# A change to a kernel

A Trainium2 kernel in raw Bass. Each change is traced through the code before it is run; then its result is given, and at the end why.

## The inputs

From the reference program:

~~~python
D_MODEL = 1024
BATCH = 1
SEQ = 256
DEPTH = 2
N_HEADS = 8
N_KV_HEADS = 2
HEAD_DIM = 64
ATTN_WIDTH = N_HEADS * HEAD_DIM
KV_WIDTH = N_KV_HEADS * HEAD_DIM
WINDOW = 128
BLOCK = 128
ROPE_DIM = HEAD_DIM // 4
ROPE_THETA = 500000.0
CONV_WIDTH = D_MODEL - ATTN_WIDTH
CONV_K = 3
MIX_WIDTH = ATTN_WIDTH + CONV_WIDTH
IN_WIDTH = ATTN_WIDTH + 2 * KV_WIDTH + 3 * CONV_WIDTH
SPLITS = (ATTN_WIDTH, ATTN_WIDTH + KV_WIDTH, ATTN_WIDTH + 2 * KV_WIDTH,
          ATTN_WIDTH + 2 * KV_WIDTH + CONV_WIDTH, ATTN_WIDTH + 2 * KV_WIDTH + 2 * CONV_WIDTH)
N_EXPERT_GROUPS = 4
EXPERTS_PER_GROUP = 8
N_EXPERTS = N_EXPERT_GROUPS * EXPERTS_PER_GROUP
TOP_K = 2
D_EXPERT = 512
MOE_BLOCK = 256
EPS = 1e-6
NEG_INF = -1e30
HEAD_DIM_2 = 128
ATTN_WIDTH_2 = N_HEADS * HEAD_DIM_2
IDX_HEADS = 16
IDX_DIM = 64
TOPK_MAX = 256
Q_BLOCK = 128
D_RNN = 1408
RNN_BLOCKS = 16
RNN_BLOCK_DIM = D_RNN // RNN_BLOCKS
CONV_WIDTH_2 = 4
LRU_C = 8.0
ROPE_THETA_2 = 10000.0
NORM_EPS = 1e-6
def setup_inputs(seed=0):
    out = dict(first_inputs(seed))
    for name, value in second_inputs(seed + 1).items():
        if name != "x":
            out[name + "_2"] = value
    return out
def setup_inputs(seed=0):
    import zlib
    import numpy as np
    out = dict(_drawn_inputs(seed))
    spreads = {}
    factors = {'attn_sink': 8.0,
     'norm_conv_out': 3.192,
     'b_router_group': 6.436,
     'b_router_expert': 4.127,
     'norm_g_2': 2.76,
     'conv_b_2': 3.291,
     'b_rg_2': 8.0,
     'b_ig_2': 8.0,
     'final_g_2': 2.78}
    for name, (base, spread) in spreads.items():
        noise = np.random.default_rng([zlib.crc32(name.encode()), seed]).standard_normal(out[name].shape)
        drawn = base * np.exp(spread * noise) if base else spread * noise
        out[name] = __import__('jax').numpy.asarray(drawn.astype(out[name].dtype))
    for name, factor in factors.items():
        out[name] = (out[name] * factor).astype(out[name].dtype)
    return out
~~~

## The kernel

This version passes the check below. Parts that the changes do not touch are left out, as marked.

~~~python
from contextlib import ExitStack
import numpy as np
import concourse.bass as bass
from concourse import mybir
F32 = mybir.dt.float32
F32R = mybir.dt.float32r
I32 = mybir.dt.int32
BF16 = mybir.dt.bfloat16
ALU = mybir.AluOpType
ACT = mybir.ActivationFunctionType
AX = mybir.AxisListType
P = 128
SEQ = 256
NT = SEQ // P
D = 1024
KD = D // P
# ... lines 17 to 20 left out
HEADS = 8
# ... lines 22 to 34 left out
ROUTER_W = GROUPS + NE
# ... lines 36 to 40 left out
RT = RNN // P
# ... lines 42 to 58 left out
CHUNKS = 4
# ... lines 60 to 76 left out
NROPE1 = NT * (HEADS + KVH) * ROT1
INV2 = HD2 // 2 + ID // 2
TWO_PI_PARTS = (6.28125, 0.0019340515136718750, 1.2556659146999e-6)
# ... lines 80 to 85 stand in the diff
    for layer in range(DEPTH):
        names += [("hT", 2 * layer, j) for j in range(2 * NT)]
        names += [("q", layer, t) for t in range(NT)]
# ... lines 89 to 100 left out
        names += [("hT", 2 * layer + 1, j) for j in range(4)]
        names += [("logits", layer, 0), ("rank", layer, 0)]
    for layer in range(DEPTH):
        names += [("hT", SECOND + layer, 0), ("hT", SECOND + layer, 1)]
        names += [("rope", layer, 0), ("hT", SECOND + layer, 2), ("hT", SECOND + layer, 3), ("rope", layer, 1)]
        for c in range(2, 14, 2):
            names += [("rope", layer, c), ("rope", layer, c + 1), ("ropeT", layer, c - 2), ("ropeT", layer, c - 1)]
        names += [("ropeT", layer, 12), ("ropeT", layer, 13)]
        names += [("xr", layer, j) for j in range(RT)]
        names += [("v", layer, j) for j in range(2)]
# ... lines 111 to 124 stand in the diff
    return {name: n for n, name in enumerate(names)}
BY_CHUNK = [(k, t) for k in range(KD) for t in range(NT)]
# ... lines 127 to 143 left out
    def settle(self):
        if self.last is not None:
            self.eng.wait_ge(*self.last)
def program(nc, x_in, cols_in, rows_in, rope1_in, gains_in, router_in, w_in, w_out, w_gate, w_up, w_down,
            positions, w_in2, w_lru, w_oa, w_or, w_o, out):
    with ExitStack() as ctx:
        def sem(name):
            return ctx.enter_context(nc.semaphore(name))
        ring = ctx.enter_context(nc.sbuf_tensor("ring", [P, RING2, SLOT_F], F32))
        x = ctx.enter_context(nc.sbuf_tensor("x", [P, NT, D], F32))
        with nc.sbuf_tensor("h", [P, NT, D], F32) as h:
            pass
        h_others = ctx.enter_context(nc.sbuf_tensor("h_others", [P, 2, NT, D], BF16))
        with nc.sbuf_tensor("hT", [P, KD, SEQ], F32) as hT:
# ... lines 158 to 162 left out
        before = ctx.enter_context(nc.sbuf_tensor("before", [P, P], F32))
# ... lines 164 to 166 left out
        rows = ctx.enter_context(nc.sbuf_tensor("rows", [P, DEPTH * (ROUTER_W + HEADS) + INV2], F32))
# ... lines 168 to 176 left out
        stat = ctx.enter_context(nc.sbuf_tensor("stat", [P, 64], F32))
# ... lines 178 to 182 left out
        with nc.sbuf_tensor("work", [P, WORK], F32) as work:
            pass
        top = {}
        def carve(phase, *shape):
            n = int(np.prod(shape))
            at = top.get(phase, 0)
            top[phase] = at + n
            assert top[phase] <= WORK, (phase, top[phase])
            v = work[:, at:at + n]
            if len(shape) == 2:
                v = v.rearrange("p (a b) -> p a b", a=shape[0])
            if len(shape) == 3:
                v = v.rearrange("p (a b c) -> p a b c", a=shape[0], b=shape[1])
            return v
        window = carve("keep1", NT, SEQ)
        cos1 = carve("keep1", NROPE1)
        sin1 = carve("keep1", NROPE1)
        w_router = carve("keep1", KD, ROUTER_W)
        router_gain = carve("keep1", KD)
        top["mix1"] = top["moe"] = top["keep1"]
        qkv = carve("mix1", NT, QW + 2 * KVW)
        top["mix1"] += -top["mix1"] % 8
        at_yT_lo = top["mix1"]
        carve("mix1", KD, SEQ)
        sq = carve("mix1", KD, SEQ)
        s1 = carve("mix1", 2, NT, SEQ)
        pT1 = carve("mix1", 2, NT, SEQ)
        qT1 = carve("mix1", HEADS // 2, SEQ)
        kT1 = carve("mix1", 2, SEQ)
        assert top["mix1"] >= WORK - 2 * SLOT_F
        yc = carve("mix1", 4, SEQ)
        yc_t = carve("mix1", SEQ)
        cu = carve("mix1", 4, SEQ + 2)
        kswap = carve("mix1", NT, KVW)
        assert top["mix1"] <= WORK - SLOT_F
        top["mix1"] = WORK - SLOT_F
        gc = carve("mix1", 4, SEQ)
        rt1 = carve("mix1", 4, NROPE1)
        xg = carve("moe", KD, 2 * SLOTS)
        pick = carve("moe", 2, NT, 2 * SLOTS)
        pair_gates = carve("moe", 2, NT, 2)
        hid = carve("moe", DE)
        hidT = carve("moe", FE * P)
        top["moe"] += -top["moe"] % 8
        at_comb = top["moe"]
        carve("moe", 2, SEQ)
        at_parts = top["moe"]
        carve("moe", NT, D // 2)
        at_pick_b = top["moe"]
        carve("moe", 2, NT, SLOTS)
        h_rest = hT[:].rearrange("p a b -> p (a b)").rearrange("p (a b) -> p a b", a=NT)
        slot_gate = stat[:, 56:57]
# ... lines 235 to 243 left out
        xr = carve("b2", RT, SEQ + TAPS2 - 1)
        top["b2"] += -top["b2"] % 8
        at_xc = top["b2"]
        xc = carve("b2", RT, SEQ)
        ra = carve("b2", RT, SEQ)
        at_ui = top["b2"]
        ui = carve("b2", RT, SEQ)
        qT = carve("b2", HEADS, SEQ)
        at_kT = top["b2"]
        kT = carve("b2", HEADS, SEQ)
        roped_at = top["b2"]
        roped = carve("b2", 4, 512)
        bias2 = carve("b2", 3 * P)
        iw = carve("b2", NT, IH)
        top["idx"] = roped_at
# ... lines 259 to 265 stand in the diff
        merged = xc.rearrange("p a b -> p (a b)")[:, 0:KD * SEQ].rearrange("p (a b) -> p a b", a=KD)
        ra_words, ui_words = (z.rearrange("p a b -> p (a b)") for z in (ra, ui))
# ... lines 268 to 272 left out
        def over_work(*parts, kind=F32R):
            got, over = [], 0
            with ExitStack() as once:
                for name, at, *shape in parts:
                    if at > over:
                        once.enter_context(nc.sbuf_tensor(f"below_{name}", [P, at - over], F32))
# ... lines 279 to 289 left out
        ctx.enter_context(nc.sbuf_tensor("under_work", [P, WORK], F32))
        with nc.sbuf_tensor("ring_tail", [P, RING - RING2, SLOT_F], F32) as ring_tail:
# ... lines 292 to 307 left out
        own_dve = sem("dve_steps")
# ... lines 309 to 349 left out
        topk_done = sem("topk_done")
        kept_ready = sem("kept_ready")
        rnn_gated = sem("rnn_gated")
        root_ready = sem("root_ready")
        hidden_ready = sem("hidden_ready")
        relu_ready = sem("relu_ready")
        negmax2 = sem("negmax2")
        exps2 = sem("exps2")
# ... lines 358 to 369 left out
        def bank(name):
            return banks[TILE[name] % BANKS]
# ... lines 372 to 377 left out
        def emptied(eng, name):
            eng.wait_ge(psum_read[TILE[name] % BANKS], uses(name))
        def col(layer, name, k, rows_=slice(0, P)):
# ... lines 381 to 468 left out
        QXR, QV, QGR, QGA, QPAIR = 5, 8, 10, 13, 15
# ... lines 470 to 673 left out
        def _(act):
# ... lines 675 to 681 left out
            def copy_hT(stage, *tiles):
                for j in tiles:
                    full(act, ("hT", stage, j))
                    act.copy(hT_part(j), bank(("hT", stage, j))[:].rearrange("p (a b) -> p a b", b=P)
                             ).then_inc(psum_read[TILE[("hT", stage, j)] % BANKS], 1)
# ... lines 687 to 692 left out
            def second_block_tables():
                act.wait_ge(consts_loaded, 48)
                act.wait_ge(lam_in, 1)
                act.activation(lam_t[:, 1], lam_t[:, 0], ACT.Exp, scale=-1.0).then_inc(lam_exp, 1)
# ... lines 697 to 699 left out
            for layer in range(DEPTH):
# ... lines 701 to 706 left out
                def round_hT(j):
                    full(act, ("hT", 2 * layer, j))
                    act.copy(hT_hi[:, 4 * (j % 2):4 * (j % 2) + 4, j // 2 * P:(j // 2 + 1) * P],
                             bank(("hT", 2 * layer, j))[:].rearrange("p (a b) -> p a b", b=P)).then_inc(x_hi1, 1)
# ... lines 711 to 744 left out
                def exponentials(hh):
                    act.wait_ge(negmax, layer * HEADS + hh + 1)
                    st = stat[:, 16 + 8 * (hh % 2):24 + 8 * (hh % 2)]
                    for qb in range(NT):
                        S(act.activation(s1[:, hh % 2, qb], s1[:, hh % 2, qb], ACT.Exp, bias=st[:, 2 + qb:3 + qb],
                                         accum_out=st[:, 4 + qb:5 + qb]))
                    S(act.activation(st[:, 6:8], st[:, 2:4], ACT.Exp,
                                     bias=rows[:, SINK0 + layer * HEADS + hh:SINK0 + layer * HEADS + hh + 1]), exps)
# ... lines 753 to 795 left out
                act.activation(small[:, 3, :, 0:GROUPS], small[:, 2, :, 0:GROUPS], ACT.Exp).then_inc(route_exp_out, 1)
                act.wait_ge(route_exp_in, 2 * layer + 2)
                act.activation(stat[:, 40:42], stat[:, 38:40], ACT.Exp).then_inc(route_exp_out, 1)
# ... lines 799 to 803 left out
                def turn(i, first):
# ... lines 805 to 810 left out
                    for p in range(4):
# ... lines 812 to 823 left out
                        for side in range(2):
                            m = m0 + T_GU + side
                            up, gate = (slice(0, 64), slice(64, P)) if side == 0 else (slice(64, P), slice(0, 64))
# ... lines 827 to 844 left out
            def square_rest(layer, t):
                emptied(act, ("out2", layer, 2 + t))
                S(act.activation(h[:, t, 512:], x[:, t, 512:], ACT.Square, accum_out=stat[:, t:t + 1]), sumsq_ready)
# ... lines 848 to 850 left out
            for layer in range(DEPTH):
# ... lines 852 to 860 left out
                for j in range(4):
                    emptied(act, ("hT", stage, j))
                act.copy(hT_hi, hT[:]).then_inc(hT_hi_ready, 1)
# ... lines 864 to 870 left out
                def empty_ropeT(c):
                    name = ("ropeT", layer, c)
                    if c < 12:
                        dst = (qT, kT, iqT)[c // 4]
# ... lines 875 to 899 left out
                def relu_dots(*js):
                    for j in js:
# ... lines 902 to 909 left out
                round_weights(QV + 1, CHUNKS, KD)
                relu_dots(6, 7, 8, 9)
# ... lines 912 to 917 stand in the diff
                for j in range(RT):
                    emptied(act, ("xr", layer, j))
                for part, js in enumerate((range(0, 5), range(5, 8), range(8, RT))):
                    for j in js:
                        full(act, ("gates", layer, j))
                        S(act.activation(ra[:, j], bank(("gates", layer, j))[:, 0:SEQ], ACT.Sigmoid,
                                         bias=col(layer, "b_rg", j)))
                        empty(("gates", layer, j), ui[:, j], bank(("gates", layer, j))[:, SEQ:2 * SEQ], ACT.Sigmoid,
                              bias=col(layer, "b_ig", j))
                    S.settle()
                    if part == 2:
                        round_weights(QGR, CHUNKS, KD)
                    for j in js:
                        S(act.activation(tanh_a[:, j], ra[:, j], ACT.Tanh, scale=decay[:, layer, j:j + 1]))
                    S.settle()
# ... lines 933 to 938 stand in the diff
                def silu_gates(j):
                    if j >= 8:
                        act.wait_ge(rnn_gated, RT * layer + j - 7)
                    elif j == 4:
                        act.wait_ge(topk_done, layer + 1)
                    empty(("gr", layer, j), gate_words[:, j % 8], bank(("gr", layer, j))[:, 0:SEQ], ACT.Silu)
                round_weights(QGR + 1, CHUNKS, KD)
                for j in range(4):
                    silu_gates(j)
                round_weights(QGR + 2, 0, CHUNKS)
                for j in range(4, 8):
                    silu_gates(j)
                round_weights(QGR + 2, CHUNKS, KD)
                def round_gate(hh, half):
                    w = arrive2(act, layer, PGA + hh // 4)
# ... lines 954 to 965 stand in the diff
                        g = chunk(layer, q, c)
                        chunk_left(act, g - CHUNKS)
                        src = chunk_words(words, q, c)
                        act.copy(w_hi[:, g % CHUNKS, 0:src.shape[1]], src).then_inc(chunk_hi, 1)
                def round_hidden(part):
                    act.wait_ge(rnn_gated, RT * (layer + 1))
                    dst, src = ((ui_hi_rest[:], ui[:, KD:]), (act_hi[:, 0:CHUNKS], ui[:, 0:CHUNKS]),
# ... lines 973 to 999 stand in the diff
                round_hidden(2)
                def round_merged(k):
# ... lines 1002 to 1004 left out
                emptied(act, ("ga", layer, HEADS - 1))
# ... lines 1006 to 1010 left out
                for pair in range(PAIRS):
                    nm, j0 = ("mb", 2 * pair) if pair < 4 else ("ma", 2 * pair - 8)
                    round_words(QPAIR + 2 * pair + 2, 1 if pair == 0 else 0, CHUNKS)
                    for j in (j0, j0 + 1):
# ... lines 1015 to 1021 stand in the diff
                            act.wait_ge(attn_gated, 2 * layer + half + 1)
                            act.copy(gated[:, 0, 4 * half:4 * half + 4], qT[:, 4 * half:4 * half + 4]).then_inc(gated_hi, 1)
# ... lines 1024 to 1028 left out
                    else:
                        round_words(QO, CHUNKS)
                        round_words(QO + 1, 0, CHUNKS)
                        for t in range(NT):
                            emptied(act, ("out2", layer, t))
                            S(act.activation(h[:, t, 0:512], x[:, t, 0:512], ACT.Square, accum_out=stat[:, 8 + t:9 + t]),
# ... lines 1035 to 1039 left out
        def _(dve):
            S = Steps(dve, own_dve)
            def mean_square(stage, t):
                dve.wait_ge(sumsq_ready, NT * stage + t + 1)
                dve.tensor_scalar(stat[:, 2 + t:3 + t], stat[:, t:t + 1], 1.0 / D, EPS, ALU.mult, ALU.add
# ... lines 1045 to 1047 left out
            def scale_rows(stage, t, dst=h, k0=0, k1=KD):
# ... lines 1049 to 1057 left out
                S(dve.scalar_tensor_tensor(out=into, in0=of, scalar=stat[:, 4 + t:5 + t], in1=by,
# ... lines 1059 to 1063 left out
            def last_hT(stage):
                name = ("hT", stage, 3)
# ... lines 1066 to 1076 left out
            def second_block_tables():
# ... lines 1078 to 1090 left out
                for part in TWO_PI_PARTS:
                    S.settle()
                    S(dve.scalar_tensor_tensor(out=ang[:], in0=cos2[:], scalar=-part, in1=ang[:],
# ... lines 1094 to 1129 left out
            def first_mixer(layer):
                stage = 2 * layer
                for j in range(4):
                    if layer == 0 and j == 2:
                        rest_of_chunks(layer, range(1))
                    name, part = ("hT", stage, j), (slice(4 * (j % 2), 4 * (j % 2) + 4), slice(j // 2 * P, (j // 2 + 1) * P))
                    dve.wait_ge(x_hi1, 4 * layer + j + 1)
                    dve.tensor_tensor(hT_lo[:, part[0], part[1]], bank(name)[:].rearrange("p (a b) -> p a b", b=P),
                                      hT_hi[:, part[0], part[1]], ALU.subtract).then_inc(psum_read[TILE[name] % BANKS], 1)
# ... lines 1139 to 1175 left out
                def logits(hh):
                    name = ("S1", layer, hh)
                    st = stat[:, 16 + 8 * (hh % 2):24 + 8 * (hh % 2)]
                    full(dve, name)
                    if hh >= 2:
                        full(dve, ("PT1", layer, hh - 2))
                    S.marks(dve.scalar_tensor_tensor(out=s1[:, hh % 2], in0=bank(name)[:].rearrange("p (a b) -> p a b", a=2),
                                                     scalar=HD1 ** -0.5, in1=window, op0=ALU.mult, op1=ALU.add),
                            psum_read[TILE[name] % BANKS], uses(name))
                    S.settle()
                    S(dve.tensor_reduce(st[:, 0:2], s1[:, hh % 2], AX.X, ALU.max))
                    S.settle()
                    S(dve.tensor_scalar(st[:, 2:4], st[:, 0:2], sink[:, hh:hh + 1], -1.0, ALU.max, ALU.mult), negmax)
                def weights(hh):
                    st = stat[:, 16 + 8 * (hh % 2):24 + 8 * (hh % 2)]
                    dve.wait_ge(exps, layer * HEADS + hh + 1)
                    S(dve.tensor_tensor(st[:, 4:6], st[:, 4:6], st[:, 6:8], ALU.add))
                    S.settle()
                    S(dve.reciprocal(st[:, 4:6], st[:, 4:6]))
                    S.settle()
                    for qb in range(NT):
                        S(dve.tensor_scalar(s1[:, hh % 2, qb], s1[:, hh % 2, qb], st[:, 4 + qb:5 + qb], None, ALU.mult),
                          probs if qb == NT - 1 else None)
# ... lines 1199 to 1255 left out
                for i in range(8):
                    hf, t, part = OUT1[i]
# ... lines 1258 to 1278 left out
            def router(layer):
# ... lines 1280 to 1286 left out
                bias = rows[:, layer * ROUTER_W:(layer + 1) * ROUTER_W]
# ... lines 1288 to 1338 left out
            def gates(layer):
# ... lines 1340 to 1452 left out
            def second(layer):
# ... lines 1454 to 1460 left out
                dve.tensor_tensor(hT_lo, hT[:], hT_hi, ALU.subtract).then_inc(hT_lo_ready, 1)
                for c in range(14):
# ... lines 1463 to 1484 left out
                    if c >= 12:
                        S.settle()
                        S(dve.tensor_copy(roped[:, c % 4, ID:2 * ID], roped[:, c % 4, 0:ID]), roped2)
                for j0 in range(0, RT, 4):
# ... lines 1489 to 1497 left out
                    for tap in range(1, TAPS2):
                        S.settle()
                        for j in piece_js:
                            name = ("xr", layer, j)
                            acc = bank(name)[:, 0:SEQ]
                            ins = dve.scalar_tensor_tensor(out=acc if tap < TAPS2 - 1 else xc[:, j],
# ... lines 1504 to 1510 left out
                def rest_of_weights(q, k0, k1):
                    w = arrive2(dve, layer, SPLIT[q][0])
                    n = w.shape[2]
                    for k in range(k0, k1):
                        g = chunk(layer, q, k)
                        dve.wait_ge(chunk_hi, g + 1)
                        dve.tensor_tensor(w_lo[:, g % CHUNKS, 0:n], w[:, k], w_hi[:, g % CHUNKS, 0:n], ALU.subtract
                                          ).then_inc(chunk_lo, 1)
# ... lines 1519 to 1542 left out
                for r in range(TOPK // 8):
                    a, b = r % 2, (r + 1) % 2
                    for sl in (slice(0, P), slice(P, 3 * P)):
# ... lines 1546 to 1548 left out
                    for sl in (slice(0, P), slice(P, 3 * P)):
                        o = 0 if sl.start == 0 else 8
                        S(dve.match_replace(wk[:, b, sl], top8[:, o:o + 8], wk[:, a, sl], TAKEN))
                    S.settle()
                S(dve.tensor_scalar(wk[:, 1], wk[:, 0], TAKEN, -NEG, ALU.is_equal, ALU.mult))
# ... lines 1554 to 1586 stand in the diff
                    b = hh % 2
                    full(dve, name)
                    if hh >= 2:
                        full(dve, ("PT2", layer, hh - 2))
                    S.marks(dve.scalar_tensor_tensor(out=s2[:, b], in0=bank(name)[:, 0:3 * P], scalar=HD2 ** -0.5,
                                                     in1=bias2, op0=ALU.mult, op1=ALU.add),
                            psum_read[TILE[name] % BANKS], uses(name))
                    S.settle()
                    S(dve.tensor_reduce(st[:, 0:1], s2[:, b, 0:P], AX.X, ALU.max))
                    S(dve.tensor_reduce(st[:, 1:2], s2[:, b, P:], AX.X, ALU.max))
                    S.settle()
                    S(dve.tensor_scalar(st[:, 2:4], st[:, 0:2], -1.0, None, ALU.mult), negmax2)
                def weights(hh):
                    st = stat[:, 16 + 8 * (hh % 2):24 + 8 * (hh % 2)]
                    b = hh % 2
                    dve.wait_ge(exps2, layer * HEADS + hh + 1)
                    S(dve.reciprocal(st[:, 4:6], st[:, 4:6]))
# ... lines 1604 to 1609 stand in the diff
                    S.marks(dve.tensor_copy(qT[:, hh], bank(name)[:, 0:SEQ]), psum_read[TILE[name] % BANKS], uses(name))
                def rest_of_words(q, c0=0, c1=None):
                    words = arrived_words(dve, layer, SPLIT[q][0])
# ... lines 1613 to 1619 left out
                def rest_of_gate(hh, half):
                    w = arrive2(dve, layer, PGA + hh // 4)
                    g = gate_chunk(layer, hh, half)
                    dve.wait_ge(chunk_hi, g + 1)
                    dve.tensor_tensor(by_k(w_lo, g), gate_words_of(w, hh, half), by_k(w_hi, g), ALU.subtract
                                      ).then_inc(chunk_lo, 1)
# ... lines 1626 to 1628 left out
                def rest_of_hidden(part):
                    ks, hi = ((slice(KD, RT), ui_hi_rest[:]), (slice(0, CHUNKS), act_hi[:, 0:CHUNKS]),
# ... lines 1631 to 1659 stand in the diff
                rest_of_hidden(2)
                rest_of_words(QPAIR + 1)
                S.settle()
                for half in range(2):
                    if half == 1:
                        rest_of_words(QPAIR + 2, 0, 1)
# ... lines 1666 to 1672 stand in the diff
                    for j in (j0, j0 + 1):
                        name = (nm, layer, j)
                        dve.wait_ge(sig_ready, layer * 16 + 2 * pair + j - j0 + 1)
                        if nm == "mb":
                            S.marks(dve.tensor_tensor(merged[:, j], sig[j % 2], bank(name)[:, SEQ:], ALU.mult),
                                    psum_read[TILE[name] % BANKS], uses(name))
                        else:
                            S.settle()
                            S.marks(dve.tensor_tensor(pT2[:, 0, 0:SEQ], sig[j % 2], bank(name)[:, SEQ:], ALU.mult),
# ... lines 1682 to 1684 left out
                    if pair == 0:
                        for half in range(2):
                            hs = slice(4 * half, 4 * half + 4)
                            dve.wait_ge(gated_hi, 2 * layer + half + 1)
                            dve.tensor_tensor(gated[:, 1, hs], qT[:, hs], gated[:, 0, hs], ALU.subtract).then_inc(gated_lo, 1)
# ... lines 1690 to 1703 left out
                def mean_of_halves(t):
                    dve.wait_ge(sumsq_ready, NT * (stage + 1) + NT * layer + NT + t + 1)
                    dve.scalar_tensor_tensor(out=stat[:, 2 + t:3 + t], in0=stat[:, t:t + 1], scalar=1.0 / D,
                                             in1=stat[:, 8 + t:9 + t], op0=ALU.mult, op1=ALU.add).then_inc(mean_ready, 1)
# ... lines 1708 to 1711 left out
                S(dve.tensor_scalar(stat[:, 8:10], stat[:, 8:10], 1.0 / D, EPS, ALU.mult, ALU.add))
# ... lines 1713 to 1737 left out
        def _(pe):
            def claim(name):
                if TILE[name] >= BANKS:
                    pe.wait_ge(psum_read[TILE[name] % BANKS], uses(name) - 1)
            def done(mm, name):
                mm.then_inc(psum_full[TILE[name] % BANKS], 1)
            def keep_clock(name, n):
                claim(name)
                for _ in range(n):
                    pe.matmul(bank(name)[:, 0:P], zeros[:], ones[:], start=True, stop=True)
            def turn_h(stage, t, idle=0):
                if idle > 0:
                    after_experts = stage == SECOND or (stage > 0 and stage % 2 == 0)
                    keep_clock(next(("hT", stage, j) for j in range(2 * t, 4)
# ... lines 1752 to 1780 left out
            for layer in range(DEPTH):
# ... lines 1782 to 1860 left out
                def mixer_out(i):
                    hf, t, part = OUT1[i]
# ... lines 1863 to 1963 left out
                def turn(i, first):
# ... lines 1965 to 1990 left out
                    for p in range(4):
# ... lines 1992 to 2001 left out
                        for side in range(2):
                            m = m0 + T_GU + side
                            up, gate = (slice(0, 64), slice(64, P)) if side == 0 else (slice(64, P), slice(0, 64))
# ... lines 2005 to 2065 left out
            for layer in range(DEPTH):
# ... lines 2067 to 2135 left out
                def split_product(q, ready=None, x_hi=hT_hi, x_lo=hT_lo, order=BY_CHUNK):
                    nm, last = SPLIT[q][1]
                    names = [(nm, layer, last - 1), (nm, layer, last)]
                    if order[0][0] == 0:
                        for name in names:
                            claim(name)
                    for k, t in order:
# ... lines 2143 to 2146 left out
                        dst, ts = bank(names[t])[:], slice(t * P, (t + 1) * P)
# ... lines 2148 to 2150 left out
                        if k == KD - 1:
                            done(mm, names[t])
                        elif t == NT - 1:
                            mm.then_inc(chunk_used, 1)
                def first_product(t, k0, k1):
                    name, w = ("rope", layer, t), arrive2(pe, layer, PROPE)
                    if k0 == 0:
                        claim(name)
                    for k in range(k0, k1):
                        if k % 4 == 0:
                            emptied(pe, ("hT", SECOND + layer, 2 * t + k // 4))
                        mm = pe.matmul(bank(name)[:], hT[:, k, t * P:(t + 1) * P], w[:, k], start=(k == 0), stop=(k == KD - 1))
                    if k1 == KD:
                        done(mm, name)
                if layer == 0:
                    keep_clock(("hT", SECOND, next(j for j in range(4) if TILE[("hT", SECOND, j)] % BANKS >= MOE_BANKS)),
                               IDLE_BETWEEN)
                else:
                    keep_clock(("hT", SECOND + layer, 0), IDLE_LAYER)
# ... lines 2170 to 2188 left out
                def indexer_dots(j):
                    names = [("dots", layer, j), ("dots", layer, j + 1)]
                    for n_ in names:
                        claim(n_)
                    cnt, w_ = (4, P) if j < 4 else (2, SEQ)
                    for k in range(cnt):
                        for odd in range(2):
# ... lines 2196 to 2199 left out
                            r = slice(64 * odd, 64 * odd + 64)
                            mm = pe.matmul(bank(names[odd])[:, k * w_:(k + 1) * w_], iqT[r, hd // 2, qb * P:(qb + 1) * P],
                                           ikT[r, 0:w_], start=True, stop=True)
                            if k == cnt - 1:
                                done(mm, names[odd])
                first_chunks, last_chunks = BY_CHUNK[0:NT * CHUNKS], BY_CHUNK[NT * CHUNKS:]
                split_product(QV, order=first_chunks)
                for c in range(8, 14):
                    emptied(pe, ("ropeT", layer, c))
# ... lines 2209 to 2212 left out
                split_product(QV + 1, order=first_chunks)
                indexer_dots(6)
# ... lines 2215 to 2224 stand in the diff
                    for g, wg_ in enumerate((wr, wi)):
                        for n, i in mine:
                            mm = pe.matmul(bank(name)[:, g * SEQ:(g + 1) * SEQ], wg_[:, n], xc[:, i],
# ... lines 2228 to 2241 stand in the diff
                    name = ("ga", layer, hh)
                    claim(name)
                    dst = bank(name)[:, 0:SEQ]
                    for half in range(2):
                        g = gate_chunk(layer, hh, half)
                        pe.wait_ge(chunk_lo, g + 1)
                        for kk in range(KD // 2):
                            k = KD // 2 * half + kk
                            pe.matmul(dst, by_k(w_hi, g)[:, kk], hT_hi[:, k], start=(k == 0), stop=False)
                            pe.matmul(dst, by_k(w_hi, g)[:, kk], hT_lo[:, k], start=False, stop=False)
                            mm = pe.matmul(dst, by_k(w_lo, g)[:, kk], hT_hi[:, k], start=False, stop=(k == KD - 1))
# ... lines 2253 to 2263 stand in the diff
                    b = hh % 2
# ... lines 2265 to 2272 stand in the diff
                    hs = slice(hh * HD2, (hh + 1) * HD2)
                    pe.matmul(bank(yn)[:, 0:SEQ], vv[:, 0, hs], pT2[:, b, 0:SEQ], start=True, stop=False)
                    done(pe.matmul(bank(yn)[:, P:SEQ], vv[:, 1, hs], pT2[:, b, 2 * P:], start=False, stop=True), yn)
                pe.wait_ge(rnn_gated, RT * (layer + 1))
# ... lines 2277 to 2329 left out
~~~

## The check

Each version is built for the chip and then run in the instruction-level simulator with its race detector on. The run must end, and the outputs must be finite and agree with the reference within bounds. A version can fail by a data race, a semaphore race, a deadlock, NaN or inf, wrong values, a read of memory that it has not written, or a refusal by the build. The simulator fills memory that was never written with NaN and refuses most reads of bytes that still belong to an earlier tile.

## Change 1, to the kernel above

~~~diff
--- before.py
+++ after.py
@@ -80,6 +80,7 @@
 ROUNDER = 12582912.0
 BESIDE_HEAD = [[("gc", 2)], [("u", 2), ("gc", 3)], [("u", 3)], [("gb", 0), ("gb", 1)], [("gb", 2)], [("gb", 3)],
                [("out1", 0), ("out1", 1)], [("out1", 2)]]
+GATES_FIRST = 4
 OUT1 = [(hf, t, part) for part in (1, 0) for hf in range(2) for t in range(NT)]
 def psum_tiles():
     names = []
@@ -111,14 +112,14 @@
         names += [("dots", layer, j) for j in range(6)]
         names += [("v", layer, j) for j in range(2, 4)]
         names += [("dots", layer, j) for j in range(6, 12)]
-        names += [("gates", layer, j) for j in range(RT)]
+        names += [("gates", layer, j) for j in range(GATES_FIRST)]
+        names += [("S2", layer, 0), ("S2", layer, 1)]
+        names += [("gates", layer, j) for j in range(GATES_FIRST, RT)]
         names += [("gr", layer, j) for j in range(RT)]
-        names += [("S2", layer, 0), ("ga", layer, 0)]
         for h in range(HEADS):
-            names += [("S2", layer, h + 1)] if h + 1 < HEADS else []
             names += [("PT2", layer, h)]
-            names += [("ga", layer, h + 1)] if h + 1 < HEADS else []
-            names += [("Y2", layer, h)]
+            names += [("S2", layer, h + 2)] if h + 2 < HEADS else []
+            names += [("ga", layer, h), ("Y2", layer, h)]
         names += [("mb", layer, j) for j in range(8)]
         names += [("ma", layer, j) for j in range(8)]
         names += [("out2", layer, j) for j in range(4)]
@@ -259,7 +260,9 @@
         carve("idx", 2, 512)
         wk = carve("idx", 2, 3 * P)
         top["att"] = 0
-        s2 = carve("att", 2, 3 * P)
+        sig_words = carve("att", 2, SEQ)
+        carve("att", SEQ)
+        s2 = hT[:].rearrange("p a b -> p (a b)")[:, 0:2 * 3 * P].rearrange("p (a b) -> p a b", a=2)
         pT2 = carve("att", 2, 3 * P)
         assert top["att"] <= RT * (SEQ + 3)
         tanh_a = xr.rearrange("p a b -> p (a b)")[:, 0:RT * SEQ].rearrange("p (a b) -> p a b", a=RT)
@@ -912,6 +915,12 @@
                 empty_v(2)
                 empty_v(3)
                 relu_dots(10, 11)
+                def exponentials2(hh):
+                    act.wait_ge(negmax2, layer * HEADS + hh + 1)
+                    st = stat[:, 16 + 8 * (hh % 2):24 + 8 * (hh % 2)]
+                    b = hh % 2
+                    S(act.activation(s2[:, b, 0:P], s2[:, b, 0:P], ACT.Exp, bias=st[:, 2:3], accum_out=st[:, 4:5]))
+                    S(act.activation(s2[:, b, P:], s2[:, b, P:], ACT.Exp, bias=st[:, 3:4], accum_out=st[:, 5:6]), exps2)
                 act.wait_ge(roped2, 14 * (layer + 1))
                 round_weights(QGR, 0, CHUNKS)
                 act.wait_ge(decay_ready, 1)
@@ -933,6 +942,8 @@
                     for j in js:
                         S(act.activation(ra[:, j], ra[:, j], ACT.Exp, scale=lam_t[:, 1, layer, j:j + 1]),
                           kept_ready if j == js[-1] else None)
+                    if part < 2:
+                        exponentials2(part)
                 round_weights(QGR + 1, 0, CHUNKS)
                 S(act.activation(tanh_a, tanh_a, ACT.Sqrt), root_ready)
                 gate_words = roped.rearrange("p a b -> p (a b)").rearrange("p (a b) -> p a b", a=8)
@@ -954,12 +965,6 @@
                     g = gate_chunk(layer, hh, half)
                     chunk_left(act, g - CHUNKS)
                     act.copy(by_k(w_hi, g), gate_words_of(w, hh, half)).then_inc(chunk_hi, 1)
-                def exponentials2(hh):
-                    act.wait_ge(negmax2, layer * HEADS + hh + 1)
-                    st = stat[:, 16 + 8 * (hh % 2):24 + 8 * (hh % 2)]
-                    b = hh % 2
-                    S(act.activation(s2[:, b, 0:P], s2[:, b, 0:P], ACT.Exp, bias=st[:, 2:3], accum_out=st[:, 4:5]))
-                    S(act.activation(s2[:, b, P:], s2[:, b, P:], ACT.Exp, bias=st[:, 3:4], accum_out=st[:, 5:6]), exps2)
                 def round_words(q, c0=0, c1=None):
                     words = arrived_words(act, layer, SPLIT[q][0])
                     for c in range(c0, chunks_of(q) if c1 is None else c1):
@@ -973,27 +978,24 @@
                                 (act_hi[:, CHUNKS:], ui[:, CHUNKS:KD]))[part]
                     act.copy(dst, src).then_inc(ui_hi_ready, 1)
                 def gate(hh):
+                    act.wait_ge(hidden_ready, KD * layer + hh + 1)
                     empty(("ga", layer, hh), ga_all[:, hh], bank(("ga", layer, hh))[:, 0:SEQ])
                 round_gate(0, 0)
                 round_gate(0, 1)
                 for j in range(8, RT):
                     silu_gates(j)
                 round_gate(1, 0)
-                exponentials2(0)
                 round_gate(1, 1)
-                act.wait_ge(hidden_ready, layer + 1)
-                gate(0)
+                act.wait_ge(hidden_ready, KD * layer + 1)
                 for hh in range(HEADS):
                     empty(("PT2", layer, hh), pT2[:, hh % 2], bank(("PT2", layer, hh))[:, 0:3 * P])
                     if hh + 2 < HEADS:
+                        exponentials2(hh + 2)
                         round_gate(hh + 2, 0)
-                    if hh + 1 < HEADS:
-                        exponentials2(hh + 1)
-                        if hh + 2 < HEADS:
-                            round_gate(hh + 2, 1)
-                        gate(hh + 1)
-                    if hh == HEADS - 2:
+                        round_gate(hh + 2, 1)
+                    elif hh == HEADS - 2:
                         round_words(QPAIR, 0, 2)
+                    gate(hh)
                 round_hidden(0)
                 round_words(QPAIR, 2, 4)
                 round_hidden(1)
@@ -1015,7 +1017,7 @@
                         full(act, (nm, layer, j))
                         if pair > 0:
                             emptied(act, (nm, layer, j - 2) if j >= 2 else ("mb", layer, 6 + j))
-                        S(act.activation(s2.rearrange("p a b -> p (a b)")[:, (j % 2) * SEQ:(j % 2 + 1) * SEQ],
+                        S(act.activation(sig_words[:, j % 2],
                                          bank((nm, layer, j))[:, 0:SEQ], ACT.Sigmoid), sig_ready)
                     if pair == 0:
                         for half in range(2):
@@ -1554,33 +1556,6 @@
                 S.settle()
                 S(dve.scalar_tensor_tensor(out=bias2, in0=wk[:, 1], scalar=NEG, in1=causal[:], op0=ALU.add, op1=ALU.add),
                   topk_done)
-                rest_of_weights(QGR, 0, CHUNKS)
-                for part, js in enumerate((slice(0, 5), slice(5, 8), slice(8, RT))):
-                    emptied(dve, ("gates", layer, js.stop - 1))
-                    if part == 2:
-                        rest_of_weights(QGR, CHUNKS, KD)
-                    S(dve.tensor_tensor(ui[:, js], ui[:, js], xc[:, js], ALU.mult))
-                    S.settle()
-                    dve.wait_ge(kept_ready, 3 * layer + part + 1)
-                    S(dve.scalar_tensor_tensor(out=ui[:, js], in0=ra[:, js], scalar=1.0, in1=ui[:, js],
-                                               op0=ALU.add, op1=ALU.mult))
-                rest_of_weights(QGR + 1, 0, KD)
-                S.settle()
-                dve.wait_ge(root_ready, layer + 1)
-                S(dve.tensor_tensor(ui, ui, tanh_a, ALU.mult))
-                rest_of_weights(QGR + 2, 0, CHUNKS)
-                S.settle()
-                for j in range(RT):
-                    if j == 3:
-                        rest_of_weights(QGR + 2, CHUNKS, CHUNKS + 2)
-                    elif j == 5:
-                        rest_of_weights(QGR + 2, CHUNKS + 2, KD)
-                    S(dve.tensor_tensor_scan(xc[:, j], ra[:, j], ui[:, j], 0.0, ALU.mult, ALU.add),
-                      hidden_ready if j == RT - 1 else None)
-                gate_words = roped.rearrange("p a b -> p (a b)").rearrange("p (a b) -> p a b", a=8)
-                def gated_hidden(j):
-                    emptied(dve, ("gr", layer, j))
-                    S(dve.tensor_tensor(ui[:, j], xc[:, j], gate_words[:, j % 8], ALU.mult), rnn_gated)
                 def logits(hh):
                     name = ("S2", layer, hh)
                     st = stat[:, 16 + 8 * (hh % 2):24 + 8 * (hh % 2)]
@@ -1604,6 +1579,30 @@
                     S.settle()
                     S(dve.tensor_scalar(s2[:, b, 0:P], s2[:, b, 0:P], st[:, 4:5], None, ALU.mult))
                     S(dve.tensor_scalar(s2[:, b, P:], s2[:, b, P:], st[:, 5:6], None, ALU.mult), probs2)
+                logits(0)
+                rest_of_weights(QGR, 0, CHUNKS)
+                logits(1)
+                for part, js in enumerate((slice(0, 5), slice(5, 8), slice(8, RT))):
+                    emptied(dve, ("gates", layer, js.stop - 1))
+                    if part == 2:
+                        rest_of_weights(QGR, CHUNKS, KD)
+                    S(dve.tensor_tensor(ui[:, js], ui[:, js], xc[:, js], ALU.mult))
+                    S.settle()
+                    dve.wait_ge(kept_ready, 3 * layer + part + 1)
+                    S(dve.scalar_tensor_tensor(out=ui[:, js], in0=ra[:, js], scalar=1.0, in1=ui[:, js],
+                                               op0=ALU.add, op1=ALU.mult))
+                    if part < 2:
+                        weights(part)
+                rest_of_weights(QGR + 1, 0, KD)
+                S.settle()
+                dve.wait_ge(root_ready, layer + 1)
+                S(dve.tensor_tensor(ui, ui, tanh_a, ALU.mult))
+                rest_of_weights(QGR + 2, 0, CHUNKS)
+                S.settle()
+                gate_words = roped.rearrange("p a b -> p (a b)").rearrange("p (a b) -> p a b", a=8)
+                def gated_hidden(j):
+                    emptied(dve, ("gr", layer, j))
+                    S(dve.tensor_tensor(ui[:, j], xc[:, j], gate_words[:, j % 8], ALU.mult), rnn_gated)
                 def attended(hh):
                     name = ("Y2", layer, hh)
                     full(dve, name)
@@ -1631,29 +1630,39 @@
                               (slice(CHUNKS, KD), act_hi[:, CHUNKS:]))[part]
                     dve.wait_ge(ui_hi_ready, 3 * layer + part + 1)
                     dve.tensor_tensor(ui_lo[:, ks], ui[:, ks], hi, ALU.subtract).then_inc(ui_lo_ready, 1)
-                S.settle()
-                rest_of_gate(0, 0)
-                rest_of_gate(0, 1)
-                for j in range(3):
-                    gated_hidden(j)
-                logits(0)
+                for j in range(RT):
+                    if j == 3:
+                        rest_of_weights(QGR + 2, CHUNKS, CHUNKS + 2)
+                    elif j == 5:
+                        rest_of_weights(QGR + 2, CHUNKS + 2, KD)
+                    elif j == 7:
+                        S.settle()
+                        for done_ in range(3):
+                            gated_hidden(done_)
+                    elif j == 8:
+                        rest_of_gate(0, 0)
+                    elif j == 9:
+                        rest_of_gate(0, 1)
+                    S(dve.tensor_tensor_scan(xc[:, j], ra[:, j], ui[:, j], 0.0, ALU.mult, ALU.add),
+                      hidden_ready if j < KD else None)
                 rest_of_gate(1, 0)
-                weights(0)
                 rest_of_gate(1, 1)
-                for j in range(3, RT):
-                    gated_hidden(j)
+                S.settle()
                 for hh in range(HEADS):
-                    if hh + 1 < HEADS:
-                        logits(hh + 1)
-                        if hh + 2 < HEADS:
-                            rest_of_gate(hh + 2, 0)
-                        weights(hh + 1)
-                        if hh + 2 < HEADS:
-                            rest_of_gate(hh + 2, 1)
-                    if hh == HEADS - 1:
+                    if hh > 0:
+                        attended(hh - 1)
+                    if hh + 2 < HEADS:
+                        logits(hh + 2)
+                        if hh < 2:
+                            for j in (range(3, 7), range(7, RT))[hh]:
+                                gated_hidden(j)
+                        rest_of_gate(hh + 2, 0)
+                        weights(hh + 2)
+                        rest_of_gate(hh + 2, 1)
+                    elif hh == HEADS - 2:
                         dve.wait_ge(chunk_lo, chunk(layer, QPAIR, 0))
                         rest_of_words(QPAIR, 0, 2)
-                    attended(hh)
+                attended(HEADS - 1)
                 rest_of_hidden(0)
                 rest_of_words(QPAIR, 2, 4)
                 rest_of_hidden(1)
@@ -1666,7 +1675,7 @@
                     dve.wait_ge(silu_ga, 2 * layer + half + 1)
                     y = qT[:, 4 * half:4 * half + 4]
                     S(dve.tensor_tensor(y, y, ga_all[:, 4 * half:4 * half + 4], ALU.mult), attn_gated)
-                sig = [s2.rearrange("p a b -> p (a b)")[:, b * SEQ:(b + 1) * SEQ] for b in range(2)]
+                sig = [sig_words[:, b] for b in range(2)]
                 for pair in range(PAIRS):
                     nm, j0 = ("mb", 2 * pair) if pair < 4 else ("ma", 2 * pair - 8)
                     rest_of_words(QPAIR + 2 * pair + 2, 1 if pair == 0 else 0, CHUNKS)
@@ -2215,10 +2224,21 @@
                 indexer_dots(8)
                 split_product(QV + 1, order=last_chunks)
                 indexer_dots(10)
+                def scores2(hh):
+                    name = ("S2", layer, hh)
+                    claim(name)
+                    pe.matmul(bank(name)[:, 0:P], qT[:, hh, 0:P], kT[:, hh, 0:P], start=True, stop=True)
+                    mm = pe.matmul(bank(name)[:, P:3 * P], qT[:, hh, P:], kT[:, hh], start=True, stop=True)
+                    done(mm, name)
                 wr, wi = arrive2(pe, layer, PLRU), arrive2(pe, layer, PLRU + 1)
                 for j in range(RT):
                     emptied(pe, ("xr", layer, j))
+                for c in range(8):
+                    emptied(pe, ("ropeT", layer, c))
                 for j in range(RT):
+                    if j == GATES_FIRST:
+                        scores2(0)
+                        scores2(1)
                     name = ("gates", layer, j)
                     claim(name)
                     mine = [(n, i) for n, (jj, i) in enumerate(BLOCK_PAIRS) if jj == j]
@@ -2228,14 +2248,6 @@
                                            start=(n == mine[0][0]), stop=(n == mine[-1][0]))
                     done(mm, name)
                 rnn_gates()
-                def scores2(hh):
-                    name = ("S2", layer, hh)
-                    claim(name)
-                    pe.matmul(bank(name)[:, 0:P], qT[:, hh, 0:P], kT[:, hh, 0:P], start=True, stop=True)
-                    mm = pe.matmul(bank(name)[:, P:3 * P], qT[:, hh, P:], kT[:, hh], start=True, stop=True)
-                    done(mm, name)
-                for c in range(8):
-                    emptied(pe, ("ropeT", layer, c))
                 for j in range(4):
                     emptied(pe, ("v", layer, j))
                 def gate(hh):
@@ -2253,11 +2265,7 @@
                         if half == 0:
                             mm.then_inc(chunk_used, 1)
                     done(mm, name)
-                scores2(0)
-                gate(0)
                 for hh in range(HEADS):
-                    if hh + 1 < HEADS:
-                        scores2(hh + 1)
                     name = ("PT2", layer, hh)
                     claim(name)
                     pe.wait_ge(probs2, layer * HEADS + hh + 1)
@@ -2265,8 +2273,9 @@
                     pe.transpose(bank(name)[:, 0:P], s2[:, b, 0:P], ident[:])
                     pe.transpose(bank(name)[:, P:2 * P], s2[:, b, P:2 * P], ident[:])
                     done(pe.transpose(bank(name)[:, 2 * P:3 * P], s2[:, b, 2 * P:], ident[:]), name)
-                    if hh + 1 < HEADS:
-                        gate(hh + 1)
+                    if hh + 2 < HEADS:
+                        scores2(hh + 2)
+                    gate(hh)
                     emptied(pe, name)
                     yn = ("Y2", layer, hh)
                     claim(yn)
~~~

### Trace

1. Hunks in order.
 - `GATES_FIRST = 4` is new.
 - `psum_tiles`: `S2` 0 and 1 go between gates 3 and 4. Each head then takes PT2 h, S2 h+2, ga h, Y2 h.
 - `att`: `sig_words` (words 0..511) and a 256-word gap stand where `s2` was. `pT2` stays at 768..1535. `s2` moves to the first 768 words of `hT`.
 - ACT: `exponentials2` is defined earlier; heads 0 and 1 run inside the recurrence parts and the others at `hh + 2`. `gate(hh)` waits on `hidden_ready`, now counted `KD` per layer. The sigmoid output goes to `sig_words`.
 - DVE: `logits(0)` and `logits(1)` move to directly behind the `bias2` write. `weights(0)` and `weights(1)` run between parts. The scans, `gated_hidden`, `rest_of_gate` and `attended` are interleaved anew.
 - PE: `scores2` and the `ropeT` waits move ahead of gate 4. In the head loop, `scores2(hh + 2)` and `gate(hh)` follow PT2.

2. PSUM order: does PE claim in list order? Call gates 0 tile n. Then S2 0 and 1 are n+4 and n+5, gates 4..10 are n+6..n+12, gr 0..10 are n+13..n+23, and PT2 0, S2 2, ga 0, Y2 0 are n+24..n+27. PE runs gates 0..3, `scores2(0)`, `scores2(1)`, gates 4..10, `rnn_gates()`, then PT2, `scores2(hh + 2)`, `gate(hh)`, Y2. The two agree. The value of `BANKS` is not printed; 8 is taken from the chip's bank count.

3. Can the early part deadlock? With 8 banks, gates 10 (n+12) needs S2 0 emptied by `logits(0)`, and gr 0 (n+13) needs S2 1 emptied by `logits(1)`. DVE runs both before its first gates wait. ACT's `exponentials2(0)` needs `negmax2` at 8·layer+1, given by `logits(0)`. `weights(0)` needs `exps2` at 8·layer+1, which ACT gives after part 0, with no dependence on DVE's part 0. `rest_of_weights(QGR, 0, CHUNKS)` needs chunks that ACT rounds before the gates. No cycle here.

4. Can the head loop deadlock? ACT's `silu_gates(8)` needs `rnn_gated` at RT·layer+1, which DVE gives at scan trip j == 7, before any head. At hh=0, PE's PT2 0 needs `probs2` 1, already given. S2 2 reuses the bank of gr 4, read by ACT. ACT runs `exponentials2(2)` after DVE's `logits(2)`, then rounds gate chunks for head 2 once PE's `gate(0)` has used theirs. Middle trip hh=2: Y2 2 needs Y2 0 emptied, and DVE runs `attended(0)` at hh=1. At hh=6 both sides handle `QPAIR` chunks 0 and 1. At hh=7 DVE does `attended(6)` and, after the loop, `attended(7)`. The loop advances.

5. `s2` over `hT`: are earlier readers of those bytes finished? `first_product` reads `hT` on PE before S2 0. The Trainium skill says matmuls complete in program order, and `full(dve, name)` in `logits(0)` waits for S2 0. ACT's rounding copy signals `hT_hi_ready`; DVE's own subtraction signals `hT_lo_ready`, which the wider chain consumes in lines not fully printed. Lines 158 to 162, which may overlay `hT`, are left out, so other aliases cannot be judged. Every `s2` value is written by `logits` before it is read.

6. `pT2` over `tanh_a`: ACT's first PT2 copy follows `act.wait_ge(hidden_ready, KD * layer + 1)`. The first scan comes after the `S.settle()` that follows `ui * tanh_a`, so the last reader of `tanh_a` is done. Reuse of `s2` slots is guarded by `full(dve, ("PT2", layer, hh - 2))`.

7. Scans: `gated_hidden(0..2)` at j == 7 follows `S.settle()` on scan 6. Heads 0 and 1 do the rest after the `S.settle()` that stands behind scan 10. `hidden_ready` rises 8 per layer, matching `KD * layer + hh + 1`. The definition of `ga_all` is left out; if it lies over `ra[:, hh]`, the wait fits exactly.

8. Removed neighbours on DVE: what now stands between the producer and the first consumer of `bias2`? The producer is `S(dve.scalar_tensor_tensor(out=bias2, in0=wk[:, 1], ...), topk_done)`. Before the change, the recurrence followed, with several `S.settle()` calls, so every `logits` came well after a completed wait. After it, only function definitions intervene before `logits(0)`.

9. Inside `logits(0)`, the first lines are `full(dve, name)`, then, with hh=0, no PT2 wait, then `S.marks(dve.scalar_tensor_tensor(out=s2[:, b], ..., in1=bias2, ...))`. Its first `S.settle()` comes after that instruction. Thus 384 columns of `bias2` are written by one Vector instruction and read by the very next one.

10. Could `full` order them by accident? It waits for PE's S2 0, whose inputs are `qT` and `kT`, gated by the ropeT waits. PE there waits on neither `topk_done` nor anything made from `bias2`. S2 0 may be full long before the top-k rounds end, so the wait can pass at once. The only printed wait on `topk_done` is ACT's, in `silu_gates` at j == 4, later and on another engine.

11. Does queue order suffice? The Trainium skill's VectorE page says the pipeline drain does not make a same-engine read-after-write safe: measured with no semaphore between, a consumer saw the tail columns of the previous output stale. The kernel's own style agrees: the `wk` step just before has `S.settle()` ahead of the `bias2` write, and `logits` settles between its own write and reduce. `settle` is a separate method issuing `wait_ge(*self.last)`; the body of `S(...)` is left out, but automatic settling would make these calls idle.

12. Remaining places: `weights(part)` waits `exps2` and settles after its reciprocal. `sig_words` occupies the same words 0..511 as the old sigmoid buffers. `att` tops out at 1536 words, below RT·259.

13. Weighing: the deadlock, slot and aliasing questions close as far as printed lines reach. The unordered `bias2` read in step 9 is present on every schedule in both layers and is met first, at `logits(0)` of layer 0. A race detector should report it before any output comparison. The forecast is a data race on `bias2` between two consecutive Vector instructions.

Verdict before the run: it fails with a data race (chance of passing: 7 in 100).

### Result

The version failed with a data race.

~~~text
RaceCondition: Single-core race (core 0)
READ(work) without proper synchronization with prior op WRITE(work) which is DVE instruction #1138, but this READ is only synchronized with DVE instructions through #1137.
Prior Instruction I-5691 : DVE TensorScalarPtr wait:S[dve_steps]>=367 out=[dt.float32@work_set+17448:[[18240, 128], [1, 384]]] in=[dt.float32@work_set+16808:[[18240, 128], [1, 384]], -1000000000000000000000000000000, dt.float32@causal_set:[[384, 128], [1, 384]]] op0=AluOpType.add reverse0=False op1=AluOpType.add reverse1=False apply_transpose=False is_tensor_scalar_addr=False is_scalar_tensor_tensor=True is_tensor_tensor_scan=False negate_second_output=False  update:S[topk_done]++1
Current Instruction I-5693 : DVE TensorScalarPtr wait:S[psum_full_3]>=23 out=[dt.float32@hT_set:[[2048, 128], [1, 384]]] in=[dt.float32@bank3_set:[[512, 128], [1, 384]], 0.08838834764831845, dt.float32@work_set+17448:[[18240, 128], [1, 384]]] op0=AluOpType.mult reverse0=False op1=AluOpType.add reverse1=False apply_transpose=False is_tensor_scalar_addr=False is_scalar_tensor_tensor=True is_tensor_tensor_scan=False negate_second_output=False  update:S[psum_read_3]++1
~~~

## Trying a fix

Steps 8 to 11 found this fault. The message's #1138, I-5691, writes `bias2` at work_set+17448; I-5693, `logits(0)`, reads those 384 columns, synchronized only through #1137. A repair can supply one `S.settle()` before `logits(0)`, which covers `logits(1)` too.

~~~diff
--- before.py
+++ after.py
@@ -1580,4 +1580,5 @@
                     S(dve.tensor_scalar(s2[:, b, 0:P], s2[:, b, 0:P], st[:, 4:5], None, ALU.mult))
                     S(dve.tensor_scalar(s2[:, b, P:], s2[:, b, P:], st[:, 5:6], None, ALU.mult), probs2)
+                S.settle()
                 logits(0)
                 rest_of_weights(QGR, 0, CHUNKS)
~~~

The settle makes Vector wait for the `bias2` write, likely through `topk_done`, before `logits(0)` reads it. The wait depends only on Vector's earlier work, so it adds no cycle and changes no semaphore total or space. What can still fail is a fault this race hid: `s2` over `hT`, whose overlays are left out, or `ga_all` against the later scans. The printed waits cover both as far as they can be read. Chance of passing: 82 in 100.

The patched version passed the check.

The run confirms that the settle closes the race and that no second fault shows in the simulator; the patched version was not run on a chip. The patch cures the fault with one wait that the read needs anyway, and every other line of the change stays. The message supports the forecast's `topk_done`: it is the only semaphore that I-5691 updates, though the body of `S(...)` is left out. The repair need not be a settle: `dve.wait_ge(topk_done, layer + 1)` in the same place would order the read as well.

## Why change 1 failed

The rule comes from the check's message and in part from the Trainium skill's VectorE page: to pass the race detector, on the Vector engine a same-engine read-after-write needs an explicit drain or a completed wait on the writer or on a later compute step of the same engine, direct or through another engine's result that depends on one of them; the passing kernel has such a wait. In the passing kernel the recurrence's `S.settle()` calls stood between the `bias2` write and every `logits`.

The chip's outcome without the wait is unclear. The page measured stale `[P,1]` scalars and a reader starting in the previous output's tail; here the read starts at the first column, in the writer's order.

The trace in hindsight. The trace found the cause before the run. Steps 8 to 10 decided it, and they hold: only definitions stand between the write and `logits(0)`, and `full` waits for a PE product that owes nothing to `bias2`.

Step 1 is wrong on a small point: `rest_of_weights(QGR, 0, CHUNKS)` stands between `logits(0)` and `logits(1)`, so only `logits(0)` is directly behind the `bias2` write.

Step 2 took 8 for the unprinted `BANKS`; the definition of `ga_all` in step 7 and the body of `S(...)` in step 11 were left out. The failing read waits on a PSUM semaphore alone, so `S.marks` adds no wait on the last step by itself. The patched version's pass settles the deadlock and aliasing doubts of steps 3 to 7 for the simulator only.

To carry over. When a block is moved up towards the producer of its operand on the Vector engine, check that an explicit drain, or a completed wait on that producer or on a later compute step of that engine, remains between them; a wait on another engine's result counts only if that result depends on the producer or on such a later step.
